# A change to a kernel

A Trainium2 kernel in raw Bass. Each change is traced through the code before it is run; then its result is given, and at the end why.

## The inputs

From the reference program:

~~~python
D_MODEL = 1024
BATCH = 1
SEQ = 512
DEPTH = 2
N_MEM = 256
D_MIX = D_MODEL
D_DIFF = D_MIX // 2
N_DIFF_HEADS = 4
DIFF_V_DIM = D_DIFF // N_DIFF_HEADS
DIFF_QK_DIM = DIFF_V_DIM // 2
ROPE_DIM = DIFF_QK_DIM // 4
ROPE_THETA = 500000.0
D_GMLP = D_MIX - D_DIFF
N_GMLP_GROUPS = 4
GMLP_GROUP_DIM = D_GMLP // N_GMLP_GROUPS
CHUNK = 128
Q_BLOCK = 128
N_CROSS_HEADS = 4
CROSS_HEAD_DIM = D_MODEL // N_CROSS_HEADS
D_FF = ((8 * D_MODEL // 3 + 255) // 256) * 256
D_IN = 3 * D_DIFF + 2 * D_GMLP
NORM_EPS = 1e-6
NEG_INF = -1e30
kernel_name = 'hybrid_diffattn_gmlp_macaron'
_drawn_inputs = setup_inputs
def setup_inputs(seed: int = 0) -> dict:
    key = jax.random.key(seed)
    ks = jax.random.split(key, 32)
    f32 = jnp.float32
    def nrm(k, shape, fan_in):
        return jax.random.normal(k, shape, f32) * (fan_in ** -0.5)
    def gain(k, shape):
        return 1.0 + 0.02 * jax.random.normal(k, shape, f32)
    L = DEPTH
    return {
        'x': jax.random.normal(ks[0], (BATCH, SEQ, D_MODEL), f32),
        'mem': jax.random.normal(ks[1], (BATCH, N_MEM, D_MODEL), f32),
        'positions': jnp.broadcast_to(jnp.arange(SEQ, dtype=jnp.int32)[None, :], (BATCH, SEQ)),
        'ffn1_norm': gain(ks[2], (L, D_MODEL)),
        'ffn1_wgu': nrm(ks[3], (L, D_MODEL, 2 * D_FF), D_MODEL),
        'ffn1_wd': nrm(ks[4], (L, D_FF, D_MODEL), D_FF),
        'mix_norm': gain(ks[5], (L, D_MODEL)),
        'w_in': nrm(ks[6], (L, D_MODEL, D_IN), D_MODEL),
        'lam_q1': 0.1 * jax.random.normal(ks[7], (L, DIFF_QK_DIM), f32),
        'lam_k1': 0.1 * jax.random.normal(ks[8], (L, DIFF_QK_DIM), f32),
        'lam_q2': 0.1 * jax.random.normal(ks[9], (L, DIFF_QK_DIM), f32),
        'lam_k2': 0.1 * jax.random.normal(ks[10], (L, DIFF_QK_DIM), f32),
        'subln': gain(ks[11], (L, DIFF_V_DIM)),
        'gmlp_ln_g': gain(ks[12], (L, N_GMLP_GROUPS, GMLP_GROUP_DIM)),
        'gmlp_ln_b': 0.02 * jax.random.normal(ks[13], (L, N_GMLP_GROUPS, GMLP_GROUP_DIM), f32),
        'gmlp_ws': nrm(ks[14], (L, N_GMLP_GROUPS, CHUNK, CHUNK), CHUNK),
        'gmlp_bs': gain(ks[15], (L, N_GMLP_GROUPS, CHUNK)),
        'w_out': nrm(ks[16], (L, D_MIX, D_MODEL), D_MIX),
        'cross_norm': gain(ks[17], (L, D_MODEL)),
        'mem_norm': gain(ks[18], (L, D_MODEL)),
        'cross_wq': nrm(ks[19], (L, D_MODEL, D_MODEL), D_MODEL),
        'cross_wkv': nrm(ks[20], (L, D_MODEL, 2 * D_MODEL), D_MODEL),
        'cross_wo': nrm(ks[21], (L, D_MODEL, D_MODEL), D_MODEL),
        'ffn2_norm': gain(ks[22], (L, D_MODEL)),
        'ffn2_wgu': nrm(ks[23], (L, D_MODEL, 2 * D_FF), D_MODEL),
        'ffn2_wd': nrm(ks[24], (L, D_FF, D_MODEL), D_FF),
        'final_norm': gain(ks[25], (D_MODEL,)),
    }
def setup_inputs(seed=0):
    import zlib
    import numpy as np
    out = dict(_drawn_inputs(seed))
    spreads = {}
    factors = {'ffn1_norm': 4.313,
     'lam_q2': 5.189,
     'subln': 4.606,
     'gmlp_ln_g': 8.0,
     'gmlp_ln_b': 8.0,
     'gmlp_bs': 5.954,
     'cross_norm': 8.0,
     'mem_norm': 8.0,
     'ffn2_norm': 6.488,
     'final_norm': 2.816}
    for name, (base, spread) in spreads.items():
        noise = np.random.default_rng([zlib.crc32(name.encode()), seed]).standard_normal(out[name].shape)
        drawn = base * np.exp(spread * noise) if base else spread * noise
        out[name] = __import__('jax').numpy.asarray(drawn.astype(out[name].dtype))
    for name, factor in factors.items():
        out[name] = (out[name] * factor).astype(out[name].dtype)
    return out
~~~

## The kernel

This version passes the check below. Parts that the changes do not touch are left out, as marked.

~~~python
import math
from contextlib import ExitStack
import numpy as np
import concourse.bass as bass
from concourse import mybir
P = 128
D = 1024
S = 512
M = 256
LAYERS = 2
FF = 2816
KT = D // P
ST = S // P
# ... lines 14 to 17 left out
HALF = 8
# ... lines 19 to 74 left out
def macaron_kernel(nc, x, mem, positions, ffn1_norm, ffn1_wgu, ffn1_wd, mix_norm, w_in,
# ... lines 76 to 86 left out
    with ctx:
# ... lines 88 to 97 left out
        ident = sb("ident", [P, P])
# ... lines 99 to 129 left out
        hn_hi = sb("hn_hi", [P, KT, S], f32r)
        hn_lo = sb("hn_lo", [P, KT, S], f32r)
        aux_at = top[0]
        mem_in = sb("mem_in", [P, MT, D])
        raw = sb("raw", [P, 2, 2048])
        w_hi_at = top[0]
        w_hi = sb("w_hi", [P, 2, 2048], f32r)
        top[0] += 256
        w_lo_at = top[0]
        w_lo = sb("w_lo", [P, 2, 2048], f32r)
# ... lines 140 to 210 left out
        pos_f = sb("pos_f", [ST, P], f32, sh + 34 * K1)
# ... lines 212 to 217 left out
        ps = ctx.enter_context(nc.psum_tensor("ps", [P, 8, 512], f32))
# ... lines 219 to 221 left out
        half_rounded = sem("half_rounded")
# ... lines 223 to 226 left out
        setup_dve = sem("setup_dve")
        setup_act = sem("setup_act")
        setup_pe = sem("setup_pe")
        w_loaded = [sem("w_loaded0"), sem("w_loaded1")]
        first_loaded = [sem("first_loaded0"), sem("first_loaded1")]
        half_split = sem("half_split")
# ... lines 233 to 246 left out
        hn_ready = sem("hn_ready")
# ... lines 248 to 254 left out
        rb_ready = sem("rb_ready")
# ... lines 256 to 354 left out
        def unit_no(L, u, i=0, per=2):
            return L * UNITS + u + per * i
        def used(L, u, i=0, per=2):
# ... lines 358 to 360 left out
        def hn_no(L, stage, t):
            return (L * STAGES + stage) * KT + t + 1
# ... lines 363 to 397 left out
        def unit_half(w, half):
            return w[:, 0, :].rearrange("p (g c) -> p g c", g=2)[:, :, half * 512:(half + 1) * 512]
# ... lines 400 to 403 left out
        def _(sp):
# ... lines 405 to 479 left out
        def _(pool):
            pool.memset(ident[:, :], 0.0).then_inc(setup_pool, 1)
# ... lines 482 to 503 left out
            def stage_sums(L, stage, stats_before):
                if L * 4 + stats_before > 1:
                    pool.wait_ge(stat_done, L * 4 + stats_before - 1)
                if stage in (0, 3):
                    pool.wait_ge(second_forms, fast_no(2 * L + stage // 3, FAST - 1))
# ... lines 509 to 541 left out
        def _(act):
# ... lines 543 to 546 left out
            for col, g in ((G_MIX, mix_norm), (G_CROSS, cross_norm), (G_FFN2, ffn2_norm),
                           (G_MEM, mem_norm)):
                load_gains(rows[col:col + LAYERS * KT, :], g.rearrange("l (t p) -> (l t) p", p=P))
            load_gains(rows[G_FINAL:G_FINAL + KT, :], final_norm.rearrange("(t p) -> t p", p=P))
            load_gains(rows[G_SUBLN:G_SUBLN + LAYERS, :], subln)
            act.dma_start(pos_i[:, :], positions[0].rearrange("(t p) -> t p", p=P)).then_inc(pos_loaded, 16)
            for n, v in enumerate([lam_q1, lam_k1, lam_q2, lam_k2]):
                act.dma_start(lam_in[:, n, :], v.rearrange("l d -> (l d)").unsqueeze(0).to_broadcast([P, LAYERS * 64]))\
                   .then_inc(lam_loaded, 16)
            def round_unit(L, u, i=0, per=2):
# ... lines 557 to 560 left out
                act.activation(w_hi[:, s, :], raw[:, s, :], ACT.Copy).then_inc(w_rounded, 1)
            def round_tile(no, m, gcol):
                act.wait_ge(h_ready, no)
                act.activation(hn_hi[:, slice(m, m + 1), :], h[:, slice(m, m + 1), :], ACT.Copy,
                               scale=gains[:, slice(gcol, gcol + 1)]).then_inc(hn_rounded, 1)
# ... lines 566 to 569 left out
            def copy_rb(n, bank):
                act.wait_ge(rb_done, n)
                act.activation(rb[:, :], ps[:, bank, :], ACT.Copy).then_inc(rb_ready, 1)
            def round_masks():
                act.wait_ge(setup_pool, 6)
                act.wait_ge(setup_dve, 1)
# ... lines 576 to 580 left out
                act.activation(pick_r[up, 0, up], ident[up, up], ACT.Copy)
                act.activation(pick_r[down, 0, up], ident[down, down], ACT.Copy)
                act.activation(pick_r[up, 1, down], ident[up, up], ACT.Copy)
                act.activation(pick_r[down, 1, down], ident[down, down], ACT.Copy).then_inc(setup_act, 1)
            def first_unit(half):
# ... lines 586 to 604 stand in the diff
            act.activation(lam_s[:, :, :], lam_s[:, :, :], ACT.Exp).then_inc(setup_act, 1)
            act.wait_ge(angles_ready, 1)
            act.activation(ang[:, 3, :, :], ang[:, 1, :, :], ACT.Sin).then_inc(setup_act, 1)
            act.activation(ang[:, 4, :, :], ang[:, 2, :, :], ACT.Sin).then_inc(setup_act, 1)
            def ffn(L, f, up, stage, rb_no, gain, next_gain, next_unit):
                F = 2 * L + f
                base = unit_no(L, up)
                at_first = (L, f) == (0, 0)
# ... lines 613 to 626 left out
                def slot_round(kind, i, slot, size):
                    u = wait_raw(kind, i)
                    act.activation(w_hi[:, slot, 0:size], raw[:, u % 2, 0:size], ACT.Copy).then_inc(w_rounded, 1)
                def whole_silu(i):
                    act.wait_ge(n_gated, whole_no(F, i))
                    act.activation(Gn[:, :], Gn[:, :], ACT.Silu).then_inc(n_silu, 1)
                def whole_hid(i):
                    act.wait_ge(n_read, whole_no(F, i))
                    act.activation(hid_hi[:, hid_slot(i), :], Gn[:, :], ACT.Copy).then_inc(hid_rounded, 1)
# ... lines 636 to 644 left out
                def first_plain(q):
                    wait_sraw(q)
                    if q:
                        act.wait_ge(first_product, step_no(F, q - 1, 1))
                    else:
                        act.wait_ge(w_used, base + 5)
                    act.activation(form_hi[:, 0:1024], sraw[q % 2][:, 1024:2048], ACT.Copy).then_inc(first_rounded, 1)
                def first_sums(q):
                    if q:
                        act.wait_ge(first_product, step_no(F, q - 1, 3))
                    act.wait_ge(form_summed, 3 * (fast_no(F, q) - 1) + 2)
                    act.activation(form_hi[:, 1024:2048], sums[:, 2:4, :].rearrange("p a c -> p (a c)"), ACT.Copy)\
                       .then_inc(first_rounded, 1)
                def second_plain(q):
                    if q < 2:
                        act.wait_ge(n_done, F + 1)
                    else:
                        act.wait_ge(second_product, step_no(F, q - 2, 3))
                    act.activation(more_hi[:, q % 2, 1024:1536], sraw[q % 2][:, 512:1024], ACT.Copy).then_inc(second_rounded, 1)
                def second_sums(q):
                    act.wait_ge(form_summed, 3 * fast_no(F, q))
                    act.activation(more_hi[:, q % 2, 0:1024], sums[:, 0:2, :].rearrange("p a c -> p (a c)"), ACT.Copy)\
                       .then_inc(second_rounded, 1)
# ... lines 668 to 682 left out
                def third_round(half):
                    u = wait_raw("N", 3)
                    act.activation(n3_half(n3_hi, half), n3_half(raw[:, u % 2, :], half), ACT.Copy).then_inc(wn_rounded, 1)
# ... lines 686 to 695 left out
                def round_third():
                    act.wait_ge(w_used, base + 3)
                    slot_round("N", 2, 0, 2048)
# ... lines 699 to 701 left out
                    pair_rounded(0)
                    pair_rounded(1)
# ... lines 704 to 711 stand in the diff
                    round_third()
# ... lines 713 to 720 stand in the diff
                whole_hid(1)
                if at_first:
# ... lines 723 to 728 left out
                down_round(0, 3)
                whole_silu(2)
# ... lines 731 to 739 stand in the diff
                for n in range(FAST):
                    c, r = gap_products(n)[0], (n - 4) % 3 if n >= 4 else None
                    if n == 4:
                        down_round(c, 0)
                    if n >= 2:
                        fast_hid(n - 2)
# ... lines 746 to 751 stand in the diff
                    else:
                        copy_c(n - 1)
# ... lines 754 to 758 left out
                    if n + 1 < FAST:
                        first_sums(n + 1)
# ... lines 761 to 768 left out
                    if n and n + 1 < FAST:
                        second_plain(n + 1)
                        second_sums(n + 1)
                final = (L, f) == (LAYERS - 1, 1)
# ... lines 773 to 777 left out
                act.activation(more_hi[:, 0, :], raw[:, u % 2, 0:1536], ACT.Copy).then_inc(w_rounded, FFN_UNITS - 3)
# ... lines 779 to 781 left out
                def round_next(n):
# ... lines 783 to 788 left out
                    act.activation(w_hi[:, n, :], raw[:, n, :], ACT.Copy).then_inc(w_rounded, 1)
# ... lines 790 to 803 left out
            for L in range(0, LAYERS):
                ffn(L, 0, UP1, 0, L * 3 + 1, L * KT + G_FFN1, G_MIX, GV)
                act.wait_ge(hn_ready, hn_no(L, 1, KT - 1))
# ... lines 807 to 907 left out
                def exponentials(s):
                    qb, b = s % 4, s % 2
                    N = (qb + 1) * P
# ... lines 911 to 997 left out
            act.wait_ge(r_ready, LAYERS * 4 + 1)
# ... lines 999 to 1004 left out
        def _(dve):
            def split_unit(L, u, i=0, per=2):
                s = u % 2
                dve.wait_ge(w_rounded, unit_no(L, u, i, per) + 1)
                z = 2048
                dve.tensor_tensor(out=w_lo[:, s, 0:z], in0=raw[:, s, 0:z], in1=w_hi[:, s, 0:z].bitcast(f32),
                                  op=ALU.subtract).then_inc(w_split, 1)
            def split_half(L, u, half):
# ... lines 1013 to 1017 left out
                last = dve.tensor_tensor(out=w_lo[:, s, c], in0=raw[:, s, c], in1=w_hi[:, s, c].bitcast(f32),
                                         op=ALU.subtract)
                if half == 1:
                    last.then_inc(w_split, 1)
            def add_tile(products, m, bank, factor):
                dve.wait_ge(w_used, products)
                dve.scalar_tensor_tensor(out=h[:, slice(m, m + 1), :], in0=ps[:, bank:bank + 1, :], scalar=factor,
                                         in1=h[:, slice(m, m + 1), :], op0=ALU.mult, op1=ALU.add).then_inc(h_ready, 1)
            def low_tile(no, m, gcol):
                dve.wait_ge(hn_rounded, no)
                dve.scalar_tensor_tensor(out=hn_lo[:, slice(m, m + 1), :], in0=h[:, slice(m, m + 1), :],
                                         scalar=gains[:, slice(gcol, gcol + 1)],
                                         in1=hn_hi[:, slice(m, m + 1), :].bitcast(f32),
                                         op0=ALU.mult, op1=ALU.subtract).then_inc(hn_ready, 1)
            def mean_square(n, bank, col=0):
                dve.wait_ge(stat_done, n - 1)
                dve.tensor_scalar(msq[:, :], ps[:, bank, col:col + ST], 1.0 / D, EPS, ALU.mult, ALU.add)\
                   .then_inc(ms_ready, 1)
            done = [0]
            def setup(ins):
                done[0] += 1
                ins.then_inc(setup_dve, 1)
                dve.wait_ge(setup_dve, done[0])
# ... lines 1041 to 1045 left out
            for j in range(HALF):
                setup(dve.memset(invf[:, j:j + 1], float(inv[j])))
            for n in range(2 * ST):
                t, c = divmod(n, 2)
                if n == 2:
                    dve.wait_ge(setup_pe, 1)
                    dve.tensor_copy(gains[:, 0:LAYERS * KT], ps[:, 7, 0:LAYERS * KT]).then_inc(setup_dve, 1)
                dve.wait_ge(x_turned, n + 1)
                dve.tensor_copy(h[:, 4 * c:4 * c + 4, t * P:(t + 1) * P],
# ... lines 1055 to 1077 stand in the diff
                setup(dve.tensor_scalar(ang[:, 0, t, :], invf[:, :], pos_t[:, t:t + 1], None, ALU.mult))
            magic = float(1.5 * 2 ** 23)
            setup(dve.tensor_scalar(ang[:, 1, :, :], ang[:, 0, :, :], 1.0 / (2 * math.pi), None, ALU.mult))
# ... lines 1081 to 1086 left out
                setup(dve.scalar_tensor_tensor(out=ang[:, 0, :, :], in0=ang[:, 1, :, :], scalar=-c,
                                               in1=ang[:, 0, :, :], op0=ALU.mult, op1=ALU.add))
            setup(dve.tensor_scalar(ang[:, 1, :, :], ang[:, 0, :, :], 3.1415925, -3.1415925, ALU.min, ALU.max))
# ... lines 1090 to 1096 stand in the diff
                                        in0=lam_in[:, 2 * n, :].rearrange("p (l d) -> p l d", d=64),
                                        in1=lam_in[:, 2 * n + 1, :].rearrange("p (l d) -> p l d", d=64), op=ALU.mult))
            dve.tensor_reduce(lam_s[:, :, :], lam_pr[:, :, :, :], AX.X, ALU.add).then_inc(lam_sums_ready, 1)
            for l in range(LAYERS):
# ... lines 1101 to 1103 left out
            setup(dve.tensor_tensor(out=neg_lam[:, :], in0=lam_s[:, 1, :], in1=lam_s[:, 0, :], op=ALU.subtract))
            for l in range(LAYERS):
                setup(dve.tensor_scalar(neg_lam[:, l:l + 1], neg_lam[:, l:l + 1], -(0.8 - 0.6 * math.exp(-0.3 * l)), None, ALU.add))
            dve.wait_ge(setup_act, 4)
            for a, src in ((0, 4), (1, 3)):
                for b in range(2):
                    setup(dve.tensor_copy(rope[:, :, a, b * HALF:(b + 1) * HALF], ang[:, src, :, :]))
            def ffn(L, f, up, stage, stat_no, next_gain, next_unit):
                F = 2 * L + f
                base = unit_no(L, up)
                final = (L, f) == (LAYERS - 1, 1)
                def pair_made(k):
                    dve.wait_ge(t_scaled, F * 4 + k + 1)
                    no = F * 12 + 3 * k
                    b = [tb[:, k % 2, a // 2, (a % 2) * HS:(a % 2 + 1) * HS] for a in range(4)]
                    t = [t_raw[:, k, n, :] for n in range(4)]
                    dve.tensor_tensor(out=t[0], in0=b[0], in1=b[1], op=ALU.subtract)
                    dve.tensor_tensor(out=t[2], in0=b[1], in1=b[3], op=ALU.subtract).then_inc(t_made, 1)
                    dve.wait_ge(t_made, no + 1)
                    dve.tensor_tensor(out=t[1], in0=t[2], in1=b[0], op=ALU.subtract).then_inc(t_made, 1)
                    dve.wait_ge(t_made, no + 2)
                    dve.tensor_tensor(out=t[3], in0=t[1], in1=b[2], op=ALU.add).then_inc(t_made, 1)
                def pair_low(k):
                    dve.wait_ge(t_rounded, F * 4 + k + 1)
                    dve.tensor_tensor(out=t_lo[:, k, :, :], in0=t_raw[:, k, :, :], in1=t_hi[:, k, :, :].bitcast(f32),
                                      op=ALU.subtract).then_inc(t_ready, 1)
                def slot_low(n, kind, i, slot, size):
                    u = up + FFN_AT[kind, i]
                    dve.wait_ge(w_rounded, base + n)
                    dve.tensor_tensor(out=w_lo[:, slot, 0:size], in0=raw[:, u % 2, 0:size],
                                      in1=w_hi[:, slot, 0:size].bitcast(f32), op=ALU.subtract).then_inc(w_split, 1)
                def banks(i):
                    return 2 * min(i, 3)
                def whole_gate(i):
                    if i < 3:
                        dve.wait_ge(w_used, base + i + 3)
                    else:
                        dve.wait_ge(n_done, F + 1)
                    if i:
                        dve.wait_ge(hid_ready, hid_no(F, i - 1))
                    dve.tensor_tensor(out=Gn[:, :], in0=ps[:, banks(i), :], in1=rb[:, :], op=ALU.mult).then_inc(n_gated, 1)
                def whole_scale(i):
                    dve.wait_ge(n_silu, whole_no(F, i))
                    dve.tensor_tensor(out=Gn[:, :], in0=Gn[:, :], in1=rb[:, :], op=ALU.mult).then_inc(n_scaled, 1)
                def whole_product(i):
                    dve.wait_ge(n_scaled, whole_no(F, i))
                    dve.tensor_tensor(out=Gn[:, :], in0=ps[:, banks(i) + 1, :], in1=Gn[:, :], op=ALU.mult)\
                       .then_inc(n_read, 1)
# ... lines 1152 to 1156 left out
                def whole_low(i):
                    hid_low(i, Gn[:, :])
# ... lines 1159 to 1168 left out
                def up1(q):
                    dve.wait_ge(first_product, step_no(F, q, 3))
                    dve.wait_ge(c_copied, fast_no(F, q))
                    dve.tensor_tensor(out=U[:, q % 2, HS:S], in0=ps[:, pair(q) + 1, 0:HS], in1=U[:, q % 2, HS:S],
                                      op=ALU.subtract).then_inc(u1_read, 1)
# ... lines 1174 to 1177 left out
                def up0(q):
                    dve.wait_ge(second_product, step_no(F, q, 3))
                    dve.wait_ge(b_copied, fast_no(F, q))
                    dve.tensor_tensor(out=U[:, q % 2, 0:HS], in0=ps[:, pair(q) + 1, 0:HS], in1=U[:, q % 2, 0:HS],
                                      op=ALU.subtract).then_inc(u0_read, 1)
# ... lines 1183 to 1191 left out
                def form_sums(q):
                    dve.wait_ge(s_loaded[q % 2], 32 * (F * (FAST // 2) + q // 2 + 1))
                    if F or q:
                        dve.wait_ge(second_forms, fast_no(F, q) - 1)
                    no = 3 * (fast_no(F, q) - 1)
                    a21, a22, a11, a12 = (sraw[q % 2][:, n * 512:(n + 1) * 512] for n in range(4))
                    dve.tensor_tensor(out=sums[:, 1:3, :], in0=sraw[q % 2][:, 512:1536].rearrange("p (a c) -> p a c", c=512),
                                      in1=a21.unsqueeze(1).to_broadcast([P, 2, 512]), op=ALU.add)\
                       .then_inc(form_summed, 1)
                    dve.wait_ge(form_summed, no + 1)
                    dve.tensor_tensor(out=sums[:, 3, :], in0=sums[:, 1, :], in1=a11, op=ALU.add).then_inc(form_summed, 1)
                    dve.wait_ge(form_summed, no + 2)
                    dve.tensor_tensor(out=sums[:, 0, :], in0=sums[:, 3, :], in1=a12, op=ALU.add).then_inc(form_summed, 1)
                def first_plain(q):
                    dve.wait_ge(first_rounded, 2 * (fast_no(F, q) - 1) + 1)
                    dve.tensor_tensor(out=form_lo[:, 0:1024], in0=sraw[q % 2][:, 1024:2048],
                                      in1=form_hi[:, 0:1024].bitcast(f32), op=ALU.subtract).then_inc(first_forms, 1)
                def first_sums(q):
                    dve.wait_ge(first_rounded, 2 * fast_no(F, q))
                    dve.tensor_tensor(out=form_lo[:, 1024:2048], in0=sums[:, 2:4, :].rearrange("p a c -> p (a c)"),
                                      in1=form_hi[:, 1024:2048].bitcast(f32), op=ALU.subtract).then_inc(first_forms, 1)
                def second_plain(q):
                    dve.wait_ge(second_rounded, 2 * (fast_no(F, q) - 1) + 1)
                    dve.tensor_tensor(out=more_lo[:, q % 2, 1024:1536], in0=sraw[q % 2][:, 512:1024],
                                      in1=more_hi[:, q % 2, 1024:1536].bitcast(f32), op=ALU.subtract).then_inc(s_split, 1)
                def second_sums(q):
                    dve.wait_ge(second_rounded, 2 * fast_no(F, q))
                    dve.tensor_tensor(out=more_lo[:, q % 2, 0:1024], in0=sums[:, 0:2, :].rearrange("p a c -> p (a c)"),
                                      in1=more_hi[:, q % 2, 0:1024].bitcast(f32), op=ALU.subtract).then_inc(second_forms, 1)
                def third_split(half):
                    u = up + FFN_AT["N", 3]
                    dve.wait_ge(wn_rounded, wn_rounded_no(F, 1 + half))
                    dve.tensor_tensor(out=n3_half(n3_lo, half), in0=n3_half(raw[:, u % 2, :], half),
                                      in1=n3_half(n3_hi, half).bitcast(f32), op=ALU.subtract)\
                       .then_inc((wn_ready, w_split)[half], 1)
                def down_split(c, p):
                    u = up + FFN_AT["DA" if p < 2 else "DB", c]
                    dve.wait_ge(wn_rounded, wn_rounded_no(F, 3 + 4 * c + p))
                    dve.tensor_tensor(out=piece(wn_lo, hid_lo, c, p), in0=raw_quarter(u, p, len(chunk_tiles(c))),
                                      in1=piece(wn_hi, hid_hi, c, p).bitcast(f32), op=ALU.subtract)\
                       .then_inc((wn_ready, w_split)[p % 2], 2 if (c, p) == (CHUNKS - 1, 1) else 1)
                def add_part(c, m):
                    dve.wait_ge(d_done, d_no(F, c, m))
                    if c:
                        dve.wait_ge(d_read, d_read_no(F, c - 1, m))
                    dve.scalar_tensor_tensor(out=h[:, m, :], in0=ps[:, down_bank(c, m), :], scalar=0.5, in1=h[:, m, :],
                                             op0=ALU.mult, op1=ALU.add).then_inc(d_read, 1)
                def add_gap(n, gap):
                    c, ends = gap_ends(n, gap)
                    for m in ends:
                        add_part(c, m)
# ... lines 1243 to 1247 left out
                at_first = (L, f) == (0, 0)
                def first_pairs():
                    pair_made(0)
                    pair_made(1)
                    if not at_first:
                        mean_square(stat_no, 6)
                    pair_low(0)
# ... lines 1255 to 1309 stand in the diff
                        form_sums(1)
                    if n >= 2:
                        fast_product_(n - 2)
                        second_plain(n)
                    if n == 4:
                        down_split(c, 0)
# ... lines 1316 to 1319 left out
                    if n >= 4:
                        second_sums(n)
                    gate0(n)
                    gate0_scale(n)
# ... lines 1324 to 1329 stand in the diff
                    if n == 0:
                        second_plain(1)
                        second_sums(1)
                        first_sums(1)
                        add_gap(0, 1)
                        down_split(1, 2)
                    elif n < 4:
                        form_sums(n + 1)
                        up1(n - 1)
                        add_gap(n, 0)
                        if n == 1:
                            down_split(1, 3)
                        gate1(n - 1)
                        first_sums(n + 1)
                        up0(n - 1)
                        fast_scale(n - 1)
                    else:
                        up1(n - 1)
                        add_gap(n, 0)
                        if n + 1 < FAST:
                            form_sums(n + 1)
                        if r == 0:
                            down_split(c, 1)
                        if r == 2:
                            down_split(c + 1, 0)
                        if n + 1 < FAST:
                            first_sums(n + 1)
                        add_gap(n, 1)
                        if r == 0:
                            down_split(c, 2)
                        gate1(n - 1)
                        if r == 1:
                            down_split(c, 3)
# ... lines 1363 to 1382 left out
                def after_add(m):
                    no = tile_no(L, stage, m)
                    if final:
                        dve.wait_ge(h_ready, no)
                        dve.tensor_scalar(scaled[:, m, :], h[:, m, :], gains[:, G_FINAL + m:G_FINAL + m + 1], None, ALU.mult)\
                           .then_inc(hn_ready, 1)
# ... lines 1389 to 1412 left out
            for L in range(0, LAYERS):
                count = [0]
                def link(ins):
                    count[0] += 1
                    ins.then_inc(dve_chain, 1)
                    dve.wait_ge(dve_chain, L * CHAIN + count[0])
# ... lines 1419 to 1423 left out
                for t in range(ST):
# ... lines 1425 to 1429 left out
                    dve.wait_ge(dve_chain, L * CHAIN + count[0])
# ... lines 1431 to 1474 left out
                dve.tensor_tensor(out=wsT_lo[:, :, :], in0=ps[:, 5, :].rearrange("p (g c) -> p g c", c=P),
                                  in1=wsT_hi[:, :, :].bitcast(f32), op=ALU.subtract).then_inc(wsT_ready, 1)
# ... lines 1477 to 1479 left out
                def scale_gu(half, bank):
                    dve.wait_ge(w_used, used(L, GU + half))
                    if half == 0:
                        dve.wait_ge(rb_ready, L * 3 + 2)
# ... lines 1484 to 1543 left out
                def maxima(s):
                    qb, b = s % 4, s % 2
                    N = (qb + 1) * P
# ... lines 1547 to 1549 left out
                def turned_low(s):
# ... lines 1551 to 1553 left out
                    dve.tensor_tensor(out=wT_lo[:, 0:qb + 1, qb * P:(qb + 1) * P],
                                      in0=ps[:, 0, 0:(qb + 1) * P].rearrange("p (k c) -> p k c", c=P),
                                      in1=wT_hi[:, 0:qb + 1, qb * P:(qb + 1) * P].bitcast(f32),
                                      op=ALU.subtract).then_inc(wT_ready, 1)
                def attn_weights(s):
                    hd, qb, b = s // 4, s % 4, s % 2
                    N = (qb + 1) * P
# ... lines 1561 to 1568 left out
                def kv_low(s):
# ... lines 1570 to 1573 left out
                    dve.tensor_tensor(out=lo, in0=ps[:, kv_bank(n), :].rearrange("p (k c) -> p k c", c=M),
                                      in1=hi.bitcast(f32), op=ALU.subtract).then_inc(kv_ready, 1)
# ... lines 1576 to 1628 left out
                def low_qc(hd):
                    b = hd % 2
                    dve.wait_ge(qc_rounded, L * 4 + hd + 1)
                    dve.tensor_tensor(out=qc_lo[:, b, :, :], in0=ps[:, 4 + 2 * b:6 + 2 * b, :],
                                      in1=qc_hi[:, b, :, :].bitcast(f32), op=ALU.subtract).then_inc(qc_ready, 1)
# ... lines 1634 to 1653 left out
                for hd in range(HEADS):
                    dve.wait_ge(wc_rounded, L * 4 + hd + 1)
                    dve.tensor_tensor(out=wc_lo[:, :, :], in0=ps[:, 2:4, :], in1=wc_hi[:, :, :].bitcast(f32),
                                      op=ALU.subtract).then_inc(wc_ready, 1)
# ... lines 1658 to 1662 left out
                    if hd == 0:
                        split_unit(L, CO)
                    dve.wait_ge(o_rounded, L * 4 + hd + 1)
                    dve.tensor_tensor(out=o_lo[:, 2 * hd:2 * hd + 2, :], in0=ps[:, 2:4, :],
                                      in1=o_hi[:, 2 * hd:2 * hd + 2, :].bitcast(f32), op=ALU.subtract)\
# ... lines 1668 to 1672 left out
                assert count[0] == CHAIN, count[0]
            mean_square(LAYERS * 4 + 1, STAT_BANK, STAT_COL)
            dve.wait_ge(r_ready, LAYERS * 4 + 1)
# ... lines 1676 to 1681 left out
        def _(pe):
# ... lines 1683 to 1688 left out
            def wtile(u, a, n=P):
                return w_hi[:, u % 2, a:a + n], w_lo[:, u % 2, a:a + n]
            def token_sums(sum_no_, bank):
                pe.wait_ge(sum_ready, sum_no_)
                for t in range(ST):
                    last = pe.matmul(ps[:, bank, t:t + 1], sumsq[:, t * P:(t + 1) * P], ones[:, 0:1],
                                     start=True, stop=True)
                last.then_inc(stat_done, 1)
            def broadcast(values, bank, done_sem):
                for t in range(ST):
# ... lines 1699 to 1705 stand in the diff
                    pe.wait_ge(x_loaded[t], 16)
                if n >= 6:
                    pe.wait_ge(h_ready, n - 5)
                if n == 2:
                    pe.wait_ge(ffn1_gain_loaded, 16)
                    g = LAYERS * KT
                    pe.transpose(ps[:, 7, 0:g], rows[0:g, :], ident[0:g, 0:g]).then_inc(setup_pe, 1)
                for m in range(4):
                    last = pe.transpose(ps[:, n % 6, m * P:(m + 1) * P],
                                        x_in[:, t, (4 * c + m) * P:(4 * c + m + 1) * P], ident[:, :])
# ... lines 1716 to 1723 stand in the diff
            def ffn(L, f, up, stage):
                F = 2 * L + f
                base = unit_no(L, up)
                start_of_all = (L, f) == (0, 0)
                final = (L, f) == (LAYERS - 1, 1)
                def wait_split(kind, i):
                    pe.wait_ge(w_split, base + FFN_AT[kind, i] + 3)
# ... lines 1731 to 1740 stand in the diff
                            hook[k]()
                        if in_halves and k == 4:
                            wait_split("N", i)
                        for g in range(2):
                            a = g * 1024 + k * P
                            last = product(ps[:, 2 * i + g, :], w_hi[:, i % 2, a:a + P], w_lo[:, i % 2, a:a + P],
# ... lines 1747 to 1752 stand in the diff
                    pe.wait_ge(wn_ready, wn_no(F, 1))
                    pe.wait_ge(rb_ready, L * 3 + (1 if f == 0 else 3))
                    pe.wait_ge(n_read, whole_no(F, 0))
                    for k in range(KT):
                        if k == 4:
                            wait_split("N", 3)
                        for g in range(2):
                            a = g * 1024 + k * P
                            last = product(ps[:, 6 + g, :], n3_hi[:, a:a + P], n3_lo[:, a:a + P],
                                           hn_hi[:, k, :], hn_lo[:, k, :], k == 0, k == KT - 1)
                    last.then_inc(n_done, 1)
                def down_tile(bank, t, weights, first, stop):
                    b = hid_slot(t)
                    return product(ps[:, bank, :], weights[0], weights[1], hid_hi[:, b, :], hid_lo[:, b, :], first, stop)
# ... lines 1767 to 1809 left out
                def last_chunk():
# ... lines 1811 to 1834 left out
                    for m in range(4, KT):
                        pe.wait_ge(h_ready, tile_no(L, stage, m - 4))
                        if m == 4:
                            wait_split("DB", CHUNKS - 1)
                        if final and m == 6:
                            pe.wait_ge(hn_ready, hn_no(LAYERS, 0, 3))
# ... lines 1841 to 1843 left out
                        if final and m == 7:
                            pe.wait_ge(hn_ready, hn_no(LAYERS, 0, 4))
# ... lines 1846 to 1861 left out
                def fast_step(q, *parts):
# ... lines 1863 to 1865 left out
                    def block(row, col):
                        return lambda k: (hn_hi[:, 4 * row + k, col * HS:(col + 1) * HS], hn_lo[:, 4 * row + k, col * HS:(col + 1) * HS])
# ... lines 1868 to 1895 left out
                    if 6 in parts:
                        pe.wait_ge(s_split, fast_no(F, q))
                        pe.wait_ge(u1_read, fast_no(F, q))
# ... lines 1899 to 1905 stand in the diff
                whole_unit(2)
                third_unit()
# ... lines 1908 to 1931 left out
            def token_unit(L, u, s, bank, n_tok, src_hi, src_lo, stage=None, wait=None, tile_done=None):
                wait_unit(L, u)
                for k4 in range(4):
                    k = 4 * s + k4
                    if stage is not None:
                        pe.wait_ge(hn_ready, hn_no(L, stage, k))
                    w1, w2 = wtile(u, k4 * 512, 512)
                    for t in range(n_tok):
                        if wait and k == 0:
                            wait(t)
                        last = product(ps[:, bank + t, :], src_hi[:, k, t * P:(t + 1) * P],
# ... lines 1943 to 1956 left out
            for L in range(0, LAYERS):
# ... lines 1958 to 1964 left out
                for s in range(2):
                    token_unit(L, QQ + s, s, 4, ST, hn_hi, hn_lo, wait=after_ms)
# ... lines 1967 to 1993 left out
                pe.wait_ge(rb_ready, L * 3 + 2)
# ... lines 1995 to 2080 left out
                for s in range(19):
                    late = s % 4 == 1 and s > 1
                    if s < 16:
                        hd, qb, b = s // 4, s % 4, s % 2
                        N = (qb + 1) * P
# ... lines 2086 to 2128 left out
                def queries(hd, ks=range(KT)):
# ... lines 2130 to 2133 left out
                    last = feature_unit(L, WQ + hd, 4 + 2 * (hd % 2), ks, hn_tile,
                                        first=ks[0] == 0, last_part=ks[-1] == KT - 1,
                                        before=(lambda k: pe.wait_ge(hn_ready, hn_no(L, 2, k))) if hd == 0 else None)
# ... lines 2137 to 2210 left out
            pe.wait_ge(hn_ready, last_tile - 2)
            for t in range(3):
                fin_turn(t, KT - 3)
            pe.wait_ge(hn_ready, last_tile - 1)
# ... lines 2215 to 2218 left out
            pe.wait_ge(h_ready, tile_no(LAYERS - 1, 3, KT - 1))
            for m in range(4, KT - 1):
                fin_turn(3, m)
            pe.wait_ge(sum_ready, (LAYERS * STAGES) * 9 - 1)
            pe.wait_ge(sq_ready, LAYERS * STAGES * KT)
# ... lines 2224 to 2229 left out
            pe.wait_ge(hn_ready, last_tile)
            for t in (0, 1, 3):
                fin_turn(t, KT - 1)
            pe.wait_ge(ms_ready, LAYERS * 4 + 1)
# ... lines 2234 to 2252 left out
~~~

## The check

Each version is built for the chip and then run in the instruction-level simulator with its race detector on. The run must end, and the outputs must be finite and agree with the reference within bounds. A version can fail by a data race, a semaphore race, a deadlock, NaN or inf, wrong values, a read of memory that it has not written, or a refusal by the build. The simulator fills memory that was never written with NaN and refuses most reads of bytes that still belong to an earlier tile.

## Change 1, to the kernel above

~~~diff
--- before.py
+++ after.py
@@ -586,19 +586,23 @@
                 act.wait_ge(first_loaded[half], 32)
                 act.activation(unit_half(w_hi, half), unit_half(raw, half), ACT.Copy)\
                    .then_inc((half_rounded, w_rounded)[half], 1)
-            for t in range(ST):
+            def square_input(t):
                 act.wait_ge(x_loaded[t], 16)
                 if t:
                     act.wait_ge(x_squared, t)
                 act.activation(tmp[:, 0:2, :], x_in[:, t, :].rearrange("p (a c) -> p a c", c=S), ACT.Square,
                                accum_out=xsq[:, t:t + 1]).then_inc(x_squared, 1)
+            square_input(0)
+            square_input(1)
+            first_unit(0)
             act.wait_ge(setup_dve, HALF + 2)
-            for m in range(KT):
+            for m in range(4):
                 round_tile(KT, m, m)
-                if m == 1:
-                    first_unit(0)
-                if m == 3:
-                    first_unit(1)
+            square_input(2)
+            square_input(3)
+            first_unit(1)
+            for m in range(4, KT):
+                round_tile(KT, m, m)
             round_unit(0, 1)
             round_masks()
             act.wait_ge(lam_sums_ready, 1)
@@ -704,8 +708,10 @@
                 if at_first:
                     act.wait_ge(setup_act, 1)
                     copy_rb(rb_no, 6)
+                    whole_silu(0)
                     round_third()
                     third_round(0)
+                    whole_hid(0)
                     third_round(1)
                 else:
                     first_pairs()
@@ -713,8 +719,9 @@
                     third_round(0)
                     third_round(1)
                     copy_rb(rb_no, 7)
-                whole_silu(0)
-                whole_hid(0)
+                if not at_first:
+                    whole_silu(0)
+                    whole_hid(0)
                 down_round(0, 0)
                 whole_silu(1)
                 down_round(0, 1)
@@ -731,9 +738,11 @@
                 whole_hid(2)
                 first_plain(0)
                 first_sums(0)
-                second_plain(0)
+                if not at_first:
+                    second_plain(0)
                 whole_silu(3)
-                second_sums(0)
+                if not at_first:
+                    second_sums(0)
                 whole_hid(3)
                 down_round(1, 0)
                 down_round(1, 1)
@@ -746,6 +755,9 @@
                     copy_y(n)
                     if n + 1 < FAST:
                         first_plain(n + 1)
+                    if n == 0 and at_first:
+                        second_plain(0)
+                        second_sums(0)
                     if n == 0:
                         second_plain(1)
                         second_sums(1)
@@ -1055,23 +1067,24 @@
                                 ps[:, n % 6, :].rearrange("p (k c) -> p k c", c=P)).then_inc(h_ready, 1)
             done[0] += 1
             low_tile(1, 0, 0)
+            low_tile(2, 1, 1)
+            low_tile(3, 2, 2)
+            low_tile(4, 3, 3)
+            dve.wait_ge(half_rounded, 1)
+            dve.tensor_tensor(out=unit_half(w_lo, 0), in0=unit_half(raw, 0), in1=unit_half(w_hi, 0).bitcast(f32),
+                              op=ALU.subtract).then_inc(half_split, 1)
             dve.wait_ge(pos_loaded, 16)
             setup(dve.tensor_copy(pos_f[:, :], pos_i[:, :]))
-            low_tile(2, 1, 1)
             dve.wait_ge(setup_pe, 2)
             setup(dve.tensor_copy(gains[:, LAYERS * KT:], ps[:, 6, LAYERS * KT:90]))
             dve.wait_ge(x_squared, ST)
             dve.tensor_scalar(msq[:, :], xsq[:, :], 1.0 / D, EPS, ALU.mult, ALU.add).then_inc(ms_ready, 1)
-            dve.wait_ge(half_rounded, 1)
-            dve.tensor_tensor(out=unit_half(w_lo, 0), in0=unit_half(raw, 0), in1=unit_half(w_hi, 0).bitcast(f32),
-                              op=ALU.subtract).then_inc(half_split, 1)
-            low_tile(3, 2, 2)
-            low_tile(4, 3, 3)
             dve.wait_ge(w_rounded, 1)
             dve.tensor_tensor(out=unit_half(w_lo, 1), in0=unit_half(raw, 1), in1=unit_half(w_hi, 1).bitcast(f32),
                               op=ALU.subtract).then_inc(w_split, 1)
             for m in range(4, KT):
                 low_tile(m + 1, m, m)
+            split_unit(0, 1)
             dve.wait_ge(setup_pe, 3)
             setup(dve.tensor_copy(pos_t[:, :], ps[:, 7, LAYERS * KT:LAYERS * KT + ST]))
             for t in range(ST):
@@ -1090,7 +1103,6 @@
             setup(dve.tensor_scalar(ang[:, 2, :, :], ang[:, 1, :, :], -1.0, None, ALU.mult))
             setup(dve.tensor_tensor(out=ang[:, 2, :, :], in0=ang[:, 2, :, :], in1=ang[:, 1, :, :], op=ALU.max))
             dve.tensor_scalar(ang[:, 2, :, :], ang[:, 2, :, :], -1.0, math.pi / 2, ALU.mult, ALU.add).then_inc(angles_ready, 1)
-            split_unit(0, 1)
             dve.wait_ge(lam_loaded, 16 * 4)
             for n in range(2):
                 setup(dve.tensor_tensor(out=lam_pr[:, n, :, :],
@@ -1255,55 +1267,93 @@
                     pair_low(1)
                 if not at_first:
                     first_pairs()
-                slot_low(3, "N", 2, 0, 2048)
-                dve.wait_ge(rb_ready, L * 3 + (1 if f == 0 else 3))
-                whole_gate(0)
-                third_split(0)
-                whole_scale(0)
-                whole_product(0)
-                third_split(1)
-                whole_low(0)
-                whole_gate(1)
-                down_split(0, 0)
-                whole_scale(1)
-                whole_product(1)
-                down_split(0, 1)
-                whole_low(1)
                 if at_first:
+                    dve.wait_ge(rb_ready, 1)
+                    whole_gate(0)
+                    whole_scale(0)
+                    slot_low(3, "N", 2, 0, 2048)
+                    whole_product(0)
+                    third_split(0)
+                    whole_low(0)
+                    third_split(1)
+                    whole_gate(1)
+                    down_split(0, 0)
+                    whole_scale(1)
+                    whole_product(1)
+                    down_split(0, 1)
+                    whole_low(1)
                     first_pairs()
-                pair_made(2)
-                pair_made(3)
-                if not at_first:
+                    pair_made(2)
+                    pair_made(3)
                     pair_low(2)
                     pair_low(3)
-                down_split(0, 2)
-                whole_gate(2)
-                down_split(0, 3)
-                whole_scale(2)
-                whole_product(2)
-                form_sums(0)
-                whole_low(2)
-                first_plain(0)
-                first_sums(0)
-                whole_gate(3)
-                second_plain(0)
-                whole_scale(3)
-                add_part(0, 0)
-                whole_product(3)
-                add_part(0, 1)
-                second_sums(0)
-                add_part(0, 2)
-                whole_low(3)
-                add_part(0, 3)
-                down_split(1, 0)
-                add_part(0, 4)
-                down_split(1, 1)
-                add_part(0, 5)
-                add_part(0, 6)
-                add_part(0, 7)
-                if at_first:
+                    down_split(0, 2)
+                    whole_gate(2)
+                    down_split(0, 3)
+                    whole_scale(2)
+                    whole_product(2)
+                    form_sums(0)
+                    whole_low(2)
+                    add_part(0, 0)
+                    first_plain(0)
+                    add_part(0, 1)
+                    whole_gate(3)
+                    first_sums(0)
+                    add_part(0, 2)
+                    whole_scale(3)
+                    add_part(0, 3)
+                    whole_product(3)
+                    down_split(1, 0)
+                    add_part(0, 4)
+                    add_part(0, 5)
+                    add_part(0, 6)
+                    whole_low(3)
+                    add_part(0, 7)
+                    down_split(1, 1)
+                else:
+                    slot_low(3, "N", 2, 0, 2048)
+                    dve.wait_ge(rb_ready, L * 3 + (1 if f == 0 else 3))
+                    whole_gate(0)
+                    third_split(0)
+                    whole_scale(0)
+                    whole_product(0)
+                    third_split(1)
+                    whole_low(0)
+                    whole_gate(1)
+                    down_split(0, 0)
+                    whole_scale(1)
+                    whole_product(1)
+                    down_split(0, 1)
+                    whole_low(1)
+                    pair_made(2)
+                    pair_made(3)
                     pair_low(2)
                     pair_low(3)
+                    down_split(0, 2)
+                    whole_gate(2)
+                    down_split(0, 3)
+                    whole_scale(2)
+                    whole_product(2)
+                    form_sums(0)
+                    whole_low(2)
+                    first_plain(0)
+                    first_sums(0)
+                    whole_gate(3)
+                    second_plain(0)
+                    whole_scale(3)
+                    add_part(0, 0)
+                    whole_product(3)
+                    add_part(0, 1)
+                    second_sums(0)
+                    add_part(0, 2)
+                    whole_low(3)
+                    add_part(0, 3)
+                    down_split(1, 0)
+                    add_part(0, 4)
+                    down_split(1, 1)
+                    add_part(0, 5)
+                    add_part(0, 6)
+                    add_part(0, 7)
                 for n in range(FAST):
                     c, r = gap_products(n)[0], (n - 4) % 3 if n >= 4 else None
                     if n == 0 and not at_first:
@@ -1324,6 +1374,8 @@
                     if n in (2, 3):
                         second_sums(n)
                     if n == 0 and at_first:
+                        second_plain(0)
+                        second_sums(0)
                         form_sums(1)
                     if n + 1 < FAST:
                         first_plain(n + 1)
@@ -1699,7 +1751,11 @@
                     last = pe.transpose(ps[:, bank, t * P:(t + 1) * P], values[:, t:t + 1].to_broadcast([P, P]),
                                         ident[:, :])
                 last.then_inc(done_sem, 1)
+            def keep_busy(count):
+                for _ in range(count):
+                    pe.transpose(ps[:, 7, 2 * P:3 * P], ident[:, :], ident[:, :])
             pe.wait_ge(setup_pool, 6)
+            keep_busy(12)
             for n in range(2 * ST):
                 t, c = divmod(n, 2)
                 if c == 0:
@@ -1716,8 +1772,7 @@
                 last.then_inc(x_turned, 1)
             pe.wait_ge(gains_loaded, 16 * 6)
             pe.transpose(ps[:, 6, 0:90], rows[:, :], ident[0:90, 0:90]).then_inc(setup_pe, 1)
-            pe.wait_ge(setup_dve, HALF + 3)
-            pe.transpose(ps[:, 7, LAYERS * KT:LAYERS * KT + ST], pos_f[:, :], ident[0:ST, 0:ST]).then_inc(setup_pe, 1)
+            keep_busy(12)
             def fin_turn(t, m):
                 return pe.transpose(ps[:, FIN_BANK[t] + m // 4, (m % 4) * P:(m % 4 + 1) * P],
                                     scaled[:, m, t * P:(t + 1) * P], ident[:, :])
@@ -1731,10 +1786,21 @@
                 def whole_unit(i, hook=None, waits=False):
                     in_halves = start_of_all and i == 0
                     if in_halves:
+                        pe.wait_ge(half_rounded, 1)
+                        for k in range(4):
+                            pe.wait_ge(hn_ready, hn_no(L, stage, k))
+                            for g in range(2):
+                                a = g * 1024 + k * P
+                                pe.matmul(ps[:, g, :], w_hi[:, 0, a:a + P], hn_hi[:, k, :], start=k == 0, stop=False)
+                                pe.matmul(ps[:, g, :], w_hi[:, 0, a:a + P], hn_lo[:, k, :], start=False, stop=False)
                         pe.wait_ge(half_split, 1)
+                        for k in range(4):
+                            for g in range(2):
+                                a = g * 1024 + k * P
+                                pe.matmul(ps[:, g, :], w_lo[:, 0, a:a + P], hn_hi[:, k, :], start=False, stop=False)
                     else:
                         wait_split("N", i)
-                    for k in range(KT):
+                    for k in range(4 if in_halves else 0, KT):
                         if waits:
                             pe.wait_ge(hn_ready, hn_no(L, stage, k))
                         if hook and k in hook:
@@ -1747,6 +1813,10 @@
                                            hn_hi[:, k, :], hn_lo[:, k, :], k == 0, k == KT - 1)
                     last.then_inc(w_used, 1)
                 def send_rb():
+                    if start_of_all:
+                        pe.wait_ge(setup_dve, HALF + 3)
+                        pe.transpose(ps[:, 7, LAYERS * KT:LAYERS * KT + ST], pos_f[:, :], ident[0:ST, 0:ST])\
+                          .then_inc(setup_pe, 1)
                     pe.wait_ge(r_ready, L * 4 + (1 if f == 0 else 4))
                     broadcast(rtok, 6 if start_of_all else 7, rb_done)
                 def third_unit():
@@ -1899,7 +1969,7 @@
                         fast_part(W, 1024, more, mixed(3), False).then_inc(second_product, 1)
                 def sum_tokens():
                     token_sums((L * STAGES + stage) * 9, 6)
-                whole_unit(0, {4: send_rb} if start_of_all else None, True)
+                whole_unit(0, {6: send_rb} if start_of_all else None, True)
                 if not start_of_all:
                     sum_tokens()
                 whole_unit(1, None if start_of_all else {4: send_rb}, True)
~~~

### Trace

1. The diff, hunk by hunk.
- ACT setup: `square_input(0,1)`, `first_unit(0)`, `round_tile` 0..3, `square_input(2,3)`, `first_unit(1)`, `round_tile` 4..7. Touches `tmp`, `xsq`, `w_hi`, `hn_hi`, `x_squared`, `half_rounded`, `w_rounded`, `hn_rounded`.
- ACT first FFN: `whole_silu(0)` and `whole_hid(0)` move earlier (`Gn`, `hid_hi`).
- ACT: `second_plain(0)` and `second_sums(0)` move into trip n=0 for `at_first` (`more_hi`, `second_rounded`).
- DVE setup: `low_tile` 1..4 and the half split come first; `split_unit(0, 1)` moves before the wait on `setup_pe` 3.
- DVE FFN: separate `at_first` order; `pair_low(2,3)` earlier.
- DVE trip n=0: `second_plain(0)`, `second_sums(0)` before `form_sums(1)`.
- PE: `keep_busy(12)` twice, writing bank 7 columns 256:384; the `pos_f` transpose and its wait leave the setup.
- PE `whole_unit(0)`: k=0..3 split into hi products and lo products, banks 0 and 1.
- PE `send_rb`: receives the `pos_f` transpose into bank 7 columns 16:20; hook moves from k=4 to k=6.

2. `keep_busy` operands. `ident` is fp32 in SBUF, the output is 128 fp32 columns inside one bank. The first call follows `pe.wait_ge(setup_pool, 6)`, the wait that already guards every later use of `ident`. Legal, and the first call precedes all other use of bank 7 in the printed lines.

3. Second `keep_busy(12)` against other users of bank 7. PE writes `ps[:, 7, 0:16]` at n=2 and increments `setup_pe` to 1. DVE at its n=2 waits `setup_pe` 1 and runs `tensor_copy(gains[:, 0:16], ps[:, 7, 0:16])`. Can the dummy transposes overlap that read? The Trainium skill, page "PSUM — Partial Sum Buffer", states that two engines on one bank and quadrant collide even on disjoint columns. PE at n=6 waits `h_ready >= 1`, at n=7 `h_ready >= 2`. DVE increments `h_ready` once per trip: values 1 and 2 come from trips n=0 and n=1. The gains copy is issued at the start of trip n=2, after both. So `h_ready >= 2` says nothing about the gains copy.

4. What follows on PE: four transposes at n=7, `pe.wait_ge(gains_loaded, 96)` (DMA completions only), the transpose into bank 6, then `keep_busy(12)` into bank 7 on all 128 partitions. The old code had `pe.wait_ge(setup_dve, HALF + 3)` at this place. `setup_dve` counts 8 memsets plus lines left out; the gains copy increments it before the `pos_f` copy does, so `HALF + 3` covered the gains copy. The diff removes that wait from here and puts it into `send_rb`, far later. The new write of bank 7 therefore has no wait that covers the DVE read of bank 7: same bank, all four quadrants, columns 256:384 against 0:16. This is an unordered PE write against a DVE read. In time they may lie close: the gains copy starts right after trip n=1's copy, while PE needs five transposes to reach the dummies. The missing edge holds on every schedule; whether the detector judges PSUM by bank or by byte, the Trainium skill does not say.

5. Moved `pos_f` transpose. In `send_rb` it follows `setup_dve >= 11`, which covers the gains copy and the `pos_f` copy. DVE reaches that copy after `low_tile` 1..4 and the half split, which need ACT `round_tile` 0..3 and `first_unit(0)`, none of which wait on PE beyond `h_ready` 8. `setup_pe` reaches 3 at k=6. PE needs `hn_ready` 7 for k=6 and 8 for k=7; DVE issues `low_tile` 5..8 and `split_unit(0, 1)` before waiting on `setup_pe` 3. No cycle there. The broadcast into bank 6 waits `r_ready` 1, which follows `ms_ready`, issued after the `setup`-waited copy from bank 6.

6. The DVE read of `pos_t` from bank 7 now comes later, after k=6. The next PE write of bank 7 is `third_unit`, which waits `n_read >= whole_no(F, 0)`; that comes from `whole_product(0)`, behind the `setup(...)` wait on the `pos_t` copy. Closed by that wait.

7. ACT setup chain. `square_input(2)` waits `x_squared` 2, `square_input(3)` waits 3; DVE waits `x_squared` 4 before `msq`. ACT waits `setup_dve >= 10` before rounding; DVE's gains copy supplies it without ACT. `w_rounded` order remains `first_unit(1)` = 1, `round_unit(0, 1)` = 2; `split_unit(0, 1)` waits `unit_no + 1` = 2, and the `w_split` order stays. The producer of `r_ready` 1 is in lines left out.

8. New matmuls. `w_hi` half 0 covers columns 0:512 and 1024:1536, which are `a = g*1024 + k*128` for k<4; the reads follow `half_rounded` 1, the `w_lo` reads follow `half_split` 1. `hn_ready` k+1 covers `hn_lo` and, through `hn_rounded`, `hn_hi`. Banks 0 and 1 were read by DVE trips n=6,7; `round_tile(KT, ...)` waits `h_ready` 8 before `hn_ready` can rise. `start=True` occurs once per bank, at k=0; the loop from k=4 passes `k == 0` false and accumulates. The body of `product` is left out; three terms hi·hi, hi·lo, lo·hi are issued here.

9. First FFN, ACT against DVE. ACT: `copy_rb`, `whole_silu(0)`, `round_third`, `third_round(0)`, `whole_hid(0)`, `third_round(1)`. DVE: gate(0) waits `w_used` base+3 and `rb_ready`; scale(0) waits silu; `slot_low(3)` waits `round_third`; product(0); `third_split(0)`; low(0) needs `whole_hid(0)`, which needs `n_read`; `third_split(1)`. Each wait of one list on the other is met by an earlier item of that other list. `w_split` increments keep their order: slot_low, third_split(1), down_split(0,1), (0,3), (1,1).

10. `pair_low(2,3)` now come before `down_split(0, 2)`, as in the other branch; they need `t_rounded` 3 and 4 from ACT, whose placement lies in lines 723 to 728, left out. ACT `whole_silu(3)` follows `first_sums(0)`, which needs only `form_summed` 2; DVE gate(3) before `first_sums(0)` needs `n_done` and `whole_low(2)`. `add_part(0, 0)` before gate(3) and `down_split(1, 0)` before `whole_low(3)`: ACT `down_round(1, 0)` follows `whole_hid(3)`, which needs `whole_product(3)`, issued earlier on DVE. The PE order after `third_unit` is left out.

11. Deferred second forms. ACT trip n=0: `copy_y(0)`, `first_plain(1)`, `second_plain(0)`, `second_sums(0)`, then q=1; `second_rounded` order is kept. `first_plain(1)` waits `first_product` step (0,1) and the load of `sraw[1]`, a different buffer from `sraw[0]`. DVE `form_sums(1)` waits `second_forms >= fast_no(F, 1) - 1`, supplied by `second_sums(0)` just before it, which also protects `sums`. `first_sums(0)` read `sums[2:4]` earlier on DVE, several instructions back. No cycle shows in the printed lines.

12. Weighing. The one fault that the printed lines show is step 4: the second `keep_busy` writes bank 7 with its covering wait removed, while DVE's gains copy reads bank 7 unordered. It lies in the setup, before any reordered FFN work, so it is met first. A deadlock in the reordered first FFN is possible through unseen lines but not shown. A byte-level detector would let the version pass. The forecast is a PSUM bank conflict reported as a data race.

Verdict before the run: it fails with a data race (chance of passing: 35 in 100).

### Result

The version failed with a data race.

~~~text
PsumBankConflict: PSUM bank conflict (core 0): PE WRITE(ps) and the earlier DVE READ(ps) both use PSUM bank 7, partitions 0-31, and nothing orders them: the earlier instruction is DVE instruction #15 and engine PE is only synchronized with DVE instructions through #14.
Prior Instruction I-4384 : DVE TensorCopy wait:S[setup_pe]>=1 out=[dt.float32@gains_53_set:[[90, 128], [1, 16]]] in=[dt.float32@ps_set+3584:[[4096, 128], [1, 16]]]  update:S[setup_dve]++1
Current Instruction I-9725 :  PE Matmult out=[dt.float32@ps_set+3840:[[4096, 128], [1, 128]]] in=[dt.float32@ident_49_set:[[128, 128], [1, 128]], dt.float32@ident_49_set:[[128, 128], [1, 128]]] start_tensor_calc=True stop_tensor_calc=True is_transpose=True tile_size=(128, 128) tile_position=(0, 0) 
~~~

## Trying a fix

Step 4 found this fault: the second `keep_busy(12)` writes bank 7 (`ps_set+3840`) unordered against DVE instruction #15, the gains copy at `ps_set+3584`; PE knows DVE through #14. PE must wait for count `HALF + 2`, on which ACT already relies before reading `gains`.

~~~diff
--- before.py
+++ after.py
@@ -1773,4 +1773,5 @@
             pe.wait_ge(gains_loaded, 16 * 6)
             pe.transpose(ps[:, 6, 0:90], rows[:, :], ident[0:90, 0:90]).then_inc(setup_pe, 1)
+            pe.wait_ge(setup_dve, HALF + 2)
             keep_busy(12)
             def fin_turn(t, m):
~~~

The wait places the second group of dummy transposes after the gains copy, whose own input needs only `setup_pe` 1, so it closes no cycle. The later `pos_f` increment follows tile rounding that waits for the same count. The number rests on likely one `setup` call in left-out lines. The reordered first FFN, the shared address of `pos_f` and the later transpose remain as risks that the first error may have hidden. Chance of passing: 77 in 100.

The patched version passed the check.

The run confirms that the wait for `HALF + 2` removes the conflict and that the reordered code ends with agreeing outputs in the simulator; the patched version was not run on a chip. The patch cures the fault. It gives up the chance of dummy transposes during the gains copy, and keeps the rest of the change. The wait could also stand before the one on `gains_loaded`. No run tested the other hunks alone.

## Why change 1 failed

The rule comes from the Trainium skill, page "PSUM — Partial Sum Buffer": two engines on one bank and quadrant collide even on disjoint columns. On a chip an overlap in time would raise `PSUM_COLLISION` and could corrupt `gains` (not run). Before the change, `pe.wait_ge(setup_dve, HALF + 3)` stood at this place and covered the gains copy.

The trace in hindsight. The forecast was right. Step 4 decided it, on the count of step 3: `h_ready >= 2` stops one DVE instruction short of the gains copy. The message settles the doubt left in steps 4 and 12: the detector reported the conflict although the columns are disjoint, so between two engines it judges PSUM by bank and partitions, not by byte. The patched version adds one wait to the failing one, so the reordered first FFN ends without deadlock in the simulator. Steps 4, 5, 7, 8, 10 and 11 rested partly on left-out lines: the `setup_dve` count, the producer of `r_ready`, the body of `product`, and the ACT and PE order.

To carry over. When filler transposes are added on PE, or a PE wait is moved elsewhere, list every other engine's access to the target PSUM bank and find what orders the new write after it: a wait whose value includes that access's own increment, or one that is ordered after it. Disjoint columns of the same bank and quadrant give no protection.
